# A change to a kernel

A Trainium2 kernel in raw Bass. Each change is traced through the code before it is run; then its result is given, and at the end why.

## The inputs

From the reference program:

~~~python
D_MODEL = 1024
BATCH = 1
SEQ = 512
DEPTH = 1
HEAD_DIM = 64
N_HEADS_A = 8
N_KV_A = 2
GROUP_A = N_HEADS_A // N_KV_A
WINDOW_A = 128
N_HEADS_B = 8
DILATED_PATTERNS = ((128, 1), (512, 4), (2048, 16))
WIDTH_A = N_HEADS_A * HEAD_DIM
WIDTH_B = N_HEADS_B * HEAD_DIM
D_MIX = WIDTH_A + WIDTH_B
KV_WIDTH_A = N_KV_A * HEAD_DIM
D_IN_PROJ = WIDTH_A + 2 * KV_WIDTH_A + 3 * WIDTH_B
N_BIAS_HEADS = N_HEADS_A + N_HEADS_B
NUM_BUCKETS = 32
MAX_DISTANCE = 1024
D_FF = 4 * D_MODEL
PLE_DIM = 256
EPS = 1e-6
NEG = -1e30
DEPTH_2 = 2
N_META = 16
GATE_CLAMP = 1.0 - 1e-6
CONV_DIM = D_MODEL // 2
CONV_K = 31
MLA_HEADS = D_MODEL // 128
Q_RANK = D_MODEL // 4
KV_RANK = D_MODEL // 8
NOPE_DIM = 64
ROPE_DIM = 32
V_DIM = 64
QK_DIM = NOPE_DIM + ROPE_DIM
ROPE_BASE = 10000.0
Q_BLOCK = 128
HGRN_HEADS = D_MODEL // 256
HGRN_DK = 128
HGRN_DV = (D_MODEL // 2) // HGRN_HEADS
HGRN_CHUNK = 64
D_FF_2 = 4 * D_MODEL
N_BRANCH = 3
N_IN = int(sum(SPLIT_SIZES))
_drawn_inputs = setup_inputs
def setup_inputs(seed=0):
    out = dict(first_inputs(seed))
    for name, value in second_inputs(seed + 1).items():
        if name != "x":
            out[name + "_2"] = value
    return out
def setup_inputs(seed=0):
    import zlib
    import numpy as np
    out = dict(_drawn_inputs(seed))
    spreads = {}
    factors = {'sink_a': 8.0,
     'g_out_a': 4.893,
     'g_out_b': 5.034,
     'g_post_mix': 3.495,
     'g_pre_mlp': 4.073,
     'g_post_mlp': 4.344,
     'b_ple_gate': 8.0,
     'g_post_ple': 4.83,
     'conv_b_2': 6.826,
     'conv_ln_b_2': 21.618,
     'q_a_norm_g_2': 8.0,
     'kv_a_norm_g_2': 3.826,
     'q_norm_g_2': 8.0,
     'k_norm_g_2': 8.0,
     'conv_ln_g_2': 3.756,
     'hgrn_lb_logits_2': 3.297,
     'hgrn_norm_g_2': 3.998}
    for name, (base, spread) in spreads.items():
        noise = np.random.default_rng([zlib.crc32(name.encode()), seed]).standard_normal(out[name].shape)
        drawn = base * np.exp(spread * noise) if base else spread * noise
        out[name] = jnp.asarray(drawn.astype(out[name].dtype))
    for name, factor in factors.items():
        out[name] = (out[name] * factor).astype(out[name].dtype)
    return out
~~~

## The kernel

This version passes the check below. Parts that the changes do not touch are left out, as marked.

~~~python
from contextlib import ExitStack, contextmanager
import numpy as np
import concourse.bass as bass
from concourse import mybir
F32 = mybir.dt.float32
F32R = mybir.dt.float32r
U8 = mybir.dt.uint8
ACT = mybir.ActivationFunctionType
ALU = mybir.AluOpType
AX = mybir.AxisListType.X
P = 128
D = 1024
KD = D // P
S = 512
META = 16
T = S + META
EPS = 1e-6
NEG = -1e30
CH = 8 * P
STAGE = 2
RING = 2
AHEAD = 2
DH = 64
WIN = 128
DILATED = ((128, 1), (512, 4), (2048, 16))
QB = S // P
REL = 1024
BW = 896
FF_GROUPS = 4
V1 = {}
_at = 0
for _name, _n in (("g_pre_mix", 8), ("g_out", 8), ("g_post_mix", 8), ("g_pre_mlp", 8), ("g_post_mlp", 8),
                  ("b_gate", 8), ("g_post_ple", 8)):
    V1[_name] = _at
    _at += _n
V1_COLS = _at
ATT_UNITS = 2 + 4 * 4
N1_CHUNKS = ATT_UNITS + KD + 16 * FF_GROUPS + KD + 2
LAYERS = 2
TAPS = 31
CONV_TILES = 4
HEADS_G = 4
GCH = 128
CHUNKS_G = S // GCH
CLAMP = 1.0 - 1e-6
LEVELS = 7
BASE = 3
PAIR_LEVELS = range(BASE, LEVELS + 1)
QK = 96
NOPE = 64
ROPE = 32
T2_TILES = 6
QT = 5
V2 = {}
_at = 0
for _name, _n in (("norm1", 8), ("conv_w", TAPS * CONV_TILES), ("conv_b", 4), ("ln_g", 4), ("ln_b", 4), ("q_a", 2),
                  ("kv_a", 1), ("q_norm", 1), ("k_norm", 1), ("k_nope", 1), ("lb0", 4), ("lb1", 4), ("second", 1), ("hgrn_g", 4),
                  ("norm2", 8)):
    V2[_name] = _at
    _at += _n
# ... lines 61 to 66 stand in the diff
def first_pair(layer, group=0):
    return PAIRS * (sum(HALVED[:layer]) + group)
AHEAD_OF_GROUPS = {1: (0,), 3: (1,), 5: (2,), 6: (3, 4)}
SPLIT_ORDER = [m + half * PAIRS for m in range(PAIRS) for half in range(2)]
HEAD_TILES = 32
FILL_LEVEL = 3
FILL_KEYS, FILL_UPDATE, FILL_OUTPUT, FILL_SUMS, FILL_SPREAD, FILL_LAST = 3, 2, 4, 4, 3, 1
LATENT_SETUP = 18
Q_SUM, K_SUM = 48, 24
PIECES = 2
ZA_PLACES = ((1, 1), (1, 2), (1, 3), (2, 2))
ZC_PLACES = ((2, 1), (2, 3), (3, 2))
FILL_BEFORE, FILL_BESIDE, FILL_BEHIND = (2, 2), (2, 1), (1, 2)
LOOPS = {
    "attention": {"bw_in0": 32, "bw_in1": 32, "eT_ready0": 9, "eT_ready1": 9, "exp_ready": 4, "max_ready": 4, "o_done": 4,
        "o_free": 4, "qk_lead": 4, "qk_split": 6, "scores_done0": 8, "scores_done1": 8, "scores_free0": 8,
        "scores_free1": 8, "stage_full0": 32, "stage_full1": 32, "tr_done0": 9, "tr_done1": 9, "unit_done0": 2,
        "unit_done1": 2, "unit_free0": 2, "unit_free1": 2, "value_ready": 1, "w_split": 4},
    "ff": {"hid_ready": 8, "lead_ready": 8, "stage_full0": 128, "stage_full1": 128, "unit_done0": 8, "unit_done1":
        8, "unit_free0": 8, "unit_free1": 8, "w_split": 16, "x_ready": 8},
}
class Counts:
    def __init__(self, eng):
        self.eng, self.seen, self.loops = eng, {}, []
    def next(self, sem, by=1):
        self.seen[sem.name] = self.seen.get(sem.name, 0) + by
        return self.now(sem)
    def now(self, sem):
        value = self.seen.get(sem.name, 0)
        for reg, per in self.loops:
            if per.get(sem.name, 0):
                value = reg * per[sem.name] + value
        return value
    @contextmanager
    def loop(self, count, per):
        before = dict(self.seen)
        with self.eng.Fori(0, count) as reg:
            self.loops.append((reg, per))
            yield reg
            self.loops.pop()
        for name, value in self.seen.items():
            once, begun = value - before.get(name, 0), before.get(name, 0)
            assert once in (0, per.get(name, 0)), f"{name}: {once} an iteration, not {per.get(name, 0)}"
            self.seen[name] = begun + count * per.get(name, 0)
class Tokens:
    def __init__(self, start, count, parts):
# ... lines 113 to 123 left out
def program(nc, xT, pT, metaT, w, w_down, w_mla, vec1, vec2, table, onehot, addmask, sink, rotary, folding, causal, pairs, out):
    ctx = ExitStack()
    with ctx:
        def sb(name, shape, dt=F32):
            return ctx.enter_context(nc.sbuf_tensor(name, shape, dt))
        def sem(name):
            return ctx.enter_context(nc.semaphore(name))
# ... lines 131 to 150 left out
        stage = at("stage", [STAGE, CH])
# ... lines 152 to 276 left out
        kk, pre, suf, fsig, vT, gs, oT, qfull = W1
        qg = [W2[6], W2[7]]
# ... lines 279 to 308 left out
        stage_full = [sem(f"stage_full{j}") for j in range(STAGE)]
        stage_free = [sem(f"stage_free{j}") for j in range(STAGE)]
        w_lead_ready = sem("w_lead_ready")
        w_split = sem("w_split")
        whole_ready = sem("whole_ready")
        lead_ready = sem("lead_ready")
        vec_in = sem("vec_in")
        x_in = [sem(f"x_in{k}") for k in range(KD)]
        rest_in = sem("rest_in")
        bias_in = sem("bias_in")
        brow_ready = sem("brow_ready")
        brow_out = sem("brow_out")
        bw_in = [sem(f"bw_in{j}") for j in range(2)]
        consts = sem("consts")
        unit_done = [sem(f"unit_done{b}") for b in range(2)]
        unit_free = [sem(f"unit_free{b}") for b in range(2)]
        sq_ready = sem("sq_ready")
        sums_done = sem("sums_done")
        last_square = sem("last_square")
        tile_square = sem("tile_square")
        tile_sums = sem("tile_sums")
        third_done = sem("third_done")
        ple_kept = sem("ple_kept")
        rms_ready = sem("rms_ready")
        inv_ready = sem("inv_ready")
        spread_done = sem("spread_done")
        ff_lead = sem("ff_lead")
        raw_lead = sem("raw_lead")
        x_ready = sem("x_ready")
        sum_ready = sem("sum_ready")
        u_ready = sem("u_ready")
        h_ready = sem("h_ready")
        m_ready = sem("m_ready")
        pt_lead = sem("pt_lead")
        pt_ready = sem("pt_ready")
        m_zero = sem("m_zero")
        hid_ready = sem("hid_ready")
        gate_ready = sem("gate_ready")
        value_ready = sem("value_ready")
        qk_lead = sem("qk_lead")
        qk_split = sem("qk_split")
        s_done = [sem(f"scores_done{b}") for b in range(2)]
        s_free = [sem(f"scores_free{b}") for b in range(2)]
        tr_done = [sem(f"tr_done{b}") for b in range(2)]
        eT_ready = [sem(f"eT_ready{b}") for b in range(2)]
        max_ready = sem("max_ready")
# ... lines 355 to 361 stand in the diff
        on_ready = sem("on_ready")
        oT_ready = [sem(f"oT_ready{b}") for b in range(2)]
        out_done = sem("out_done")
        consts2_in = sem("consts2_in")
        layer_begun = sem("layer_begun")
        hc_padded = sem("hc_padded")
        lb_max_ready = sem("lb_max_ready")
        lb_exp_ready = sem("lb_exp_ready")
        sig_ready = sem("sig_ready")
        conv_ready = sem("conv_ready")
        centred = sem("centred")
        ln_ready = sem("ln_ready")
        lnsig_ready = sem("lnsig_ready")
        c_ready = sem("c_ready")
        mean_done = sem("mean_done")
        csq_ready = sem("csq_ready")
        cqsum_ready = sem("cqsum_ready")
        lnsums_done = sem("lnsums_done")
        lnspread_done = sem("lnspread_done")
        za_ready = sem("za_ready")
        za_whole = sem("za_whole")
        zc_whole = sem("zc_whole")
        gt_ready = sem("gt_ready")
        za_lead = sem("za_lead")
        zc_lead = sem("zc_lead")
        zb_lead = sem("zb_lead")
        y_ready = sem("y_ready")
        mix_lead = sem("mix_lead")
        mix_ready = sem("mix_ready")
        f_sig = sem("f_sig")
        q_ready = sem("q_ready")
        v_ready = sem("v_ready")
        vtok_ready = sem("vtok_ready")
        level_ready = sem("level_ready")
        pair_done = [sem(f"pair_done{b}") for b in range(2)]
        pair_free = [sem(f"pair_free{b}") for b in range(2)]
        a_ready = sem("a_ready")
        kfull_ready = sem("kfull_ready")
        kft_done = sem("kft_done")
        kft_ready = sem("kft_ready")
        upd_done = sem("upd_done")
        state_ready = sem("state_ready")
        go_done = sem("go_done")
        go_copied = sem("go_copied")
        gss_done = sem("gss_done")
        vtr_done = sem("vtr_done")
        zc_ready = sem("zc_ready")
        mlaw_in = [sem(f"mlaw_in{b}") for b in range(2)]
        qk_raw = sem("qk_raw")
        qk_ready = sem("qk_ready")
        vt_ready = sem("vt_ready")
        c_done = [sem(f"causal_done{b}") for b in range(2)]
        c_free = [sem(f"causal_free{b}") for b in range(2)]
        qmax_ready = sem("qmax_ready")
        qexp_ready = sem("qexp_ready")
        ctr_done = [sem(f"ctr_done{b}") for b in range(2)]
        cT_ready = [sem(f"cT_ready{b}") for b in range(2)]
        co_done = sem("co_done")
# ... lines 420 to 426 stand in the diff
        d_split = sem("d_split")
        d_done = sem("d_done")
        d_taken = sem("d_taken")
        d_copied = sem("d_copied")
        d_split1 = sem("d_split1")
        squared = sem("squared")
        sum_raw = sem("sum_raw")
        part_lead = sem("part_lead")
        block_ready = sem("block_ready")
        sums_ready = sem("sums_ready")
        passed = sem("passed")
        T0 = Tokens(0, S, 1)
        T1 = Tokens(META, S, 1)
        def psum_of(b, tok, m=P):
            return ps[0:m, 2 * b:2 * b + tok.parts, 0:tok.width]
        T2 = Tokens(0, T, 2)
        def norm1_gain(layer, k):
            c = V2["norm1"] + k
            return v2all[:, layer, c:c + 1]
        def kept_tokens(layer):
            return T2 if layer < LAYERS - 1 else T1
        ATT_PER, FF_PER = (LOOPS[x] for x in ("attention", "ff"))
        def step_count(pair, step):
            return STEPS * pair + step + 1
        def rest_count(pair, step):
            return (STEPS - 1) * pair + step + (step == 0)
        def tiles4(x):
            return x.rearrange("p (k m) -> p k m", m=P)
        sum_bank = tiles4(ps[:, 7, :])
        def step_source(pair, step):
            if step == 1:
                return sum_bank
            if step in (4, 5):
                return tiles4(s3raw[:, :] if step == 4 else s4raw[:, :])
            return tiles4(dstage[:, pair % 2, {0: 0, 2: 0, 3: 1, 6: 3}[step], :])
        def level_blocks(x, size, half):
            cols = T if 2 * size <= META else S
            return x[:, 0:cols].rearrange("p (n two b) -> p n two b", two=2, b=size)[:, :, half, :]
        def level_total(x, size, half):
            v = level_blocks(x, size, half)
            return v[:, :, size - 1:size].to_broadcast([P, v.shape[1], size])
        HEADS = ((True, 0), (True, 1), (False, 0), (False, 1))
        def key_blocks(banded, b):
            return range(max(0, b - 1), min(QB, b + 2)) if banded else range(QB)
        def weights_of(hd, b):
            first = int(HEADS[hd][0])
# ... lines 473 to 485 left out
        def _(sp):
# ... lines 487 to 493 left out
            with sp.Fori(1, (N1_CHUNKS + N2_CHUNKS + AHEAD) // STAGE) as i:
                for j in range(STAGE):
                    sp.wait_ge(stage_free[j], i)
                    sp.dma_start(stage[:, j, :], w[bass.ds(STAGE * i + j, 1)].rearrange("o p n -> p (o n)")).then_inc(stage_full[j], 16)
        @block.gpsimd
        def _(pool):
# ... lines 500 to 514 left out
            def rest_of_chunk(j, pieces=1, lead=None, rest=None):
                lead, dst = (wh[:, j, :], wl[:, j, :]) if lead is None else (lead, rest)
                pool.wait_ge(w_lead_ready, n.next(w_lead_ready))
                for piece in range(pieces):
                    cols = slice(piece * D // pieces, (piece + 1) * D // pieces)
                    rest = pool.tensor_tensor(dst[:, cols], stage[:, j, cols], lead[:, cols].bitcast(F32), ALU.subtract)
                rest.then_inc(w_split, 1)
                pool.drain().then_inc(stage_free[j], 1)
            def rest_of_weights(count, pieces=1):
                with n.loop(count // 2, {w_lead_ready.name: 2}):
                    for j in range(2):
                        rest_of_chunk(j, pieces)
            def rest_of_step(pair, step):
                if step == 1:
                    return
                pool.wait_ge(d_lead, step_count(pair, step))
                pool.tensor_tensor(tiles4(dl[step][:, :]), step_source(pair, step), tiles4(dh[step][:, :].bitcast(F32)),
                                   ALU.subtract).then_inc(d_split, 1)
            rest_of_weights(ATT_UNITS + KD, PIECES)
            rest_of_chunk(0, PIECES, lead=wxh, rest=wxl)
            for j in (1, 0):
                rest_of_chunk(j, PIECES)
            pool.wait_ge(tile_sums, 1)
            rest_of_chunk(1, PIECES, lead=wxh, rest=wxl)
            for j in range(2):
                rest_of_chunk(j)
            pool.memset(amat, 0.0)
            pool.memset(atail, 0.0)
            pool.drain().then_inc(consts, 1)
            for dst, src in ((trig, rotary), (triT, causal), (fold[:, :], folding), (pairf, pairs), (v2all[:, :, :], vec2)):
                pool.dma_start(dst, src).then_inc(consts2_in, 16)
            for half in range(2):
                rest_of_chunk(half)
                pool.memset(M[:, half * PAIRS:(half + 1) * PAIRS, META:], 0.0).then_inc(m_zero, 1)
            rest_of_weights(16 * FF_GROUPS - 8)
            rest_of_chunk(0)
            rest_of_chunk(1, lead=wxh, rest=wxl)
            for j in range(2):
                rest_of_chunk(j)
            for k in range(KD):
                pool.wait_ge(lead_ready, (2 + FF_GROUPS) * KD + k + 1)
                pool.tensor_tensor(Ul1[:, k, META:], H[:, k, META:], Uh[:, k, META:].bitcast(F32), ALU.subtract).then_inc(u_ready, 1)
            rest_of_chunk(0, lead=wxh, rest=wxl)
            rest_of_chunk(1)
            rest_of_weights(KD - 2)
            for layer in range(LAYERS):
# ... lines 561 to 567 stand in the diff
                        rest_of_step(first_pair(layer), step)
                for g in range(HALVED[layer]):
                    first = first_pair(layer, g)
                    for u in range(KD):
                        rest_of_chunk(u % STAGE)
                        if g == 0 and u in (2, 3):
                            rest_of_step(first, u + 3)
                    for p in range(PAIRS - (g == HALVED[layer] - 1)):
                        for step in range(STEPS):
                            rest_of_step(first + p + 1, step)
                if HALVED[layer] < FF_GROUPS:
                    rest_of_weights(16)
        @block.tensor
        def _(pe):
            n = Counts(pe)
            at = {"chunk": 0, "unit": 0, "parts": 0}
            def split_chunk(halves=None):
                slot = at["chunk"] % STAGE
                at["chunk"] += 1
                pe.wait_ge(w_split, n.next(w_split))
                lead, rest = (wh[:, slot, :], wl[:, slot, :]) if halves is None else halves
                return [[half[:, j * P:(j + 1) * P] for half in (lead, rest)] for j in range(8)]
            def unit_steps(weights, acts, tok):
                b = at["unit"] % 2
                at["unit"] += 1
                pe.wait_ge(unit_free[b], n.next(unit_free[b]))
                for k, (wt, a) in enumerate(zip(weights, acts)):
                    for h in range(tok.parts):
                        mm = pe.matmul(ps[:, 2 * b + h, 0:tok.width], wt, tok.part(a, h), start=(k == 0), stop=(k == len(acts) - 1))
                    if k == len(acts) - 1:
                        mm.then_inc(unit_done[b], 1)
                    yield k
            def split_steps(weights, acts, tok, ready=None, halfway=None, bank=None):
                if bank is None:
                    b = at["unit"] % 2
                    at["unit"] += 1
                    pe.wait_ge(unit_free[b], n.next(unit_free[b]))
                    bank, done = 2 * b, unit_done[b]
                else:
                    done = third_done
                for k, ((w_lead, w_rest), (a_lead, a_rest)) in enumerate(zip(weights, acts)):
                    if ready is not None:
                        pe.wait_ge(ready, n.next(ready))
                    if halfway is not None and k == 4:
                        halfway()
                    for h in range(tok.parts):
# ... lines 614 to 723 left out
            def heads(following):
                nothing = iter(())
                phase(0, 2, unit_of_block(), new=3)
                phase(1, 3, unit_of_block() if following else nothing, lambda: transpose_values(vbT), new=1)
                values_copied()
                phase(2, 0 if following else None, unit_of_block() if following else nothing, new=1 if following else 0)
                phase(3, 1 if following else None, unit_of_block() if following else nothing, new=1 if following else 0)
# ... lines 731 to 880 left out
            def recurrence_units(kept):
                for _ in range(4 * (HEADS_G - 1)):
# ... lines 883 to 887 left out
            for layer in range(LAYERS):
# ... lines 889 to 903 left out
                    mm = pe.matmul(ps[:, 4 + half, 0:T2.width], lnmean[:, :], T2.part(oT, half), start=True, stop=True)
                mm.then_inc(mean_done, 1)
                split_project(U2k, T2, 1)
                pe.wait_ge(csq_ready, n.next(csq_ready))
                pe.wait_ge(cqsum_ready, n.next(cqsum_ready))
                pe.sem_inc(passed, 1)
                for j, src in enumerate((ckvsq, cqsq[0], zsq[0])):
                    if j == 2:
                        pe.wait_ge(sum_ready, n.next(sum_ready))
                    for i in range(T2.tiles):
                        mm = pe.matmul(ps[0:T2.rows, 6, (2 - j) * T2_TILES + i:(2 - j) * T2_TILES + i + 1], src[:, i * T2.rows:(i + 1) * T2.rows],
                                       ones[:, 0:1], start=(i == 0), stop=(i == T2.tiles - 1))
                for i in range(T2.tiles):
                    mm = pe.matmul(ps[0:T2.rows, 6, 18 + 2 * i:20 + 2 * i], ropesq[:, i * T2.rows:(i + 1) * T2.rows],
                                   ones[NOPE:QK, 0:2], start=(i == 0), stop=(i == T2.tiles - 1))
                mm.then_inc(lnsums_done, 1)
                split_unit(split_chunk(), U2k, T2, halfway=lambda: spread_into(4, T2, 0).then_inc(lnspread_done, 1))
                spread_into(6, T2, 1, waits=False).then_inc(lnspread_done, 1)
                pe.wait_ge(ln_ready, n.next(ln_ready))
                spread_into(4, T2, 2, waits=False).then_inc(lnspread_done, 1)
                steps = recurrence_units(kept)
                def fill(count):
                    for _ in range(count):
                        next(steps)
                def recur():
                    for level in PAIR_LEVELS:
                        fill(FILL_LEVEL)
                        if level == BASE:
                            pe.wait_ge(v_ready, n.next(v_ready))
                        if level == 5:
                            for c in range(CHUNKS_G):
                                mm = pe.transpose(ps[:, 7, c * GCH:(c + 1) * GCH], vT[:, c * GCH:(c + 1) * GCH], ident[:, :])
                            mm.then_inc(vtr_done, 1)
                        pair_products(level)
                    fill(FILL_KEYS)
                    pe.wait_ge(vtok_ready, n.next(vtok_ready))
                    pe.wait_ge(kfull_ready, n.next(kfull_ready))
                    pe.sem_inc(passed, 1)
                    pe.transpose(ps[0:META, 6, 0:P], vT[:, S:T], ident[:, :])
                    for c in range(CHUNKS_G):
                        mm = pe.transpose(ps[:, 7, c * GCH:(c + 1) * GCH], kfull[:, c * GCH:(c + 1) * GCH], ident[:, :])
                    mm.then_inc(kft_done, 1)
                    fill(FILL_UPDATE)
                    pe.wait_ge(kft_ready, n.next(kft_ready))
                    for c in range(CHUNKS_G):
                        mm = pe.matmul(ps[:, 6, c * GCH:(c + 1) * GCH], kft[:, c, :], vtok[:, c, :], start=True, stop=True)
# ... lines 950 to 955 stand in the diff
                        dst = ps[:, 7, cols] if c < CHUNKS_G else ps[:, 6, 96:96 + META]
                        inner = amat[:, c, :] if c < CHUNKS_G else atail
                        mm = pe.matmul(dst, vtok[0:rows, c, :], inner, start=True, stop=(c == 0))
                        if c > 0:
                            mm = pe.matmul(dst, state[:, c, :], qfull[:, cols], start=False, stop=True)
                    mm.then_inc(go_done, 1)
                    fill(FILL_SUMS)
                    pe.wait_ge(go_copied, n.next(go_copied))
                    for i in range(T2.tiles):
                        mm = pe.matmul(ps[0:T2.rows, 6, 112 + i:113 + i], gsq[:, i * T2.rows:(i + 1) * T2.rows], ones[:, 0:1],
                                       start=(i == 0), stop=(i == T2.tiles - 1))
                    mm.then_inc(gss_done, 1)
                    fill(FILL_SPREAD)
                    pe.wait_ge(inv_ready, n.next(inv_ready))
                    for i in range(T2.tiles):
                        dst = ps[:, 7, i * T2.rows:(i + 1) * T2.rows] if i < T2.tiles - 1 else ps[:, 6, P:P + T2.rows]
                        mm = pe.matmul(dst, inverses[0:T2.rows, 0, i:i + 1].to_broadcast([T2.rows, P]), ident[0:T2.rows, 0:T2.rows],
                                       start=True, stop=True)
                    mm.then_inc(spread_done, 1)
                    fill(FILL_LAST)
                pe.wait_ge(c_ready, n.next(c_ready))
                pe.sem_inc(passed, 1)
                for _ in range(HEADS_G):
                    recur()
                def causal_score(hd, i):
                    if i < QT - 1:
                        b = i % 2
                        pe.wait_ge(c_free[b], n.next(c_free[b]))
                        pe.matmul(ps[:, 4 + b, 0:(i + 1) * P], qh_of[hd][:, i * P:(i + 1) * P],
                                  kh_of[hd][:, 0:(i + 1) * P], start=True, stop=True).then_inc(c_done[b], 1)
                        return
                    for b in range(2):
                        pe.wait_ge(c_free[b], n.next(c_free[b]))
                        pe.matmul(ps[0:META, 4 + b, 0:T2.width], qh_of[hd][:, S:T], T2.part(kh_of[hd], b),
                                  start=True, stop=True).then_inc(c_done[b], 1)
                def causal_transpose(hd, i):
                    tb = (hd * QT + i) % 2
                    rows = P if i < QT - 1 else META
                    e = exps_of(hd, i)
                    pe.wait_ge(qexp_ready, n.next(qexp_ready))
                    pe.sem_inc(passed, 1)
                    for j in range(i + 1):
                        keys = P if j < QT - 1 else META
                        mm = pe.transpose(ps[0:keys, TRB[tb], j * rows:(j + 1) * rows], e[:, j * P:j * P + keys], ident[0:rows, 0:rows])
                    mm.then_inc(ctr_done[tb], 1)
                def causal_weigh(pair, hd, i):
# ... lines 1002 to 1050 left out
                def latent_units():
# ... lines 1052 to 1055 left out
                    for pair in range(4):
                        yield from split_steps(split_chunk(), U2k, kept)
                        tiles = split_chunk()
                        if pair == 0:
                            pe.wait_ge(zc_ready, n.next(zc_ready, HEADS_G))
# ... lines 1061 to 1117 left out
        def _(act):
            n = Counts(act)
            at = {"unit": 0, "chunk": 0}
# ... lines 1121 to 1124 left out
            def split_weights(lead=None):
                slot = at["chunk"] % STAGE
                at["chunk"] += 1
# ... lines 1128 to 1336 left out
            def heads(t, following):
                def new_queries():
                    if following:
                        query_leads(qa2)
                    copy_values(vb)
                    if following:
# ... lines 1343 to 1345 left out
                for b in phase(0, lambda: evacuate(vbT, T0, ready=value_ready), True):
                    exp_block(1, b)
                    if b == 0 and following:
# ... lines 1349 to 1351 left out
                for b in phase(2, (lambda: query_leads(qb2)) if following else nothing, False):
                    exp_block(3, b)
                    if b == 0 and following:
                        load_biases(1, (2 * t + 10, 2 * t + 11))
                    if not following:
# ... lines 1357 to 1359 left out
                for b in phase(3, (lambda: key_leads(kb2)) if following else nothing, following):
                    if following:
# ... lines 1362 to 1451 left out
            for layer in range(LAYERS):
# ... lines 1453 to 1482 left out
                def queries(h):
                    evacuate(qg[h % 2], T2, ready=q_ready, split=True)
# ... lines 1485 to 1514 left out
                def fill(count):
                    for _ in range(count):
                        at["tile"] += 1
                        tile, own = at["tile"], HEAD_TILES * (HEADS_G - 1)
                        if tile <= own and tile % KD == 0:
                            h, kind = (tile // KD - 1) // 4 + 1, (tile // KD - 1) % 4
                            if kind == 0:
                                forget()
                            elif kind == 1:
                                queries(h)
                            else:
                                keep_sigmoid(Hs[6] if kind == 2 else Hs[5])
                        elif tile > own and tile % 8 == 4:
                            take()
                        elif tile > own and tile % 8 == 0:
                            used_up()
# ... lines 1531 to 1533 left out
                def recur(h):
# ... lines 1535 to 1560 left out
                    fill(FILL_LAST)
# ... lines 1562 to 1565 left out
                for h in range(HEADS_G):
                    recur(h)
                load_pair(1)
                lead_of_output(HEADS_G - 1)
# ... lines 1570 to 1662 left out
                def fill(count):
                    for _ in range(count):
                        next(steps)
# ... lines 1666 to 1716 left out
        def _(dve):
# ... lines 1718 to 1727 left out
            def times(dst, a, b):
                return dve.scalar_tensor_tensor(dst, a, 1.0, b, ALU.mult, ALU.mult)
# ... lines 1730 to 1920 left out
            def pair_of_tiles(dst, pair, p, tok, following, done_tile=None):
                width = tok.count // 2
                main, side, other = 4 + pair % 2, 6, 5 - pair % 2
                for step in range(STEPS):
# ... lines 1925 to 1935 left out
                    if following and step == (2, 1, 0, 0)[p]:
                        first_sums(pair + 1)
                    if following and step == (4, 2, 1, 1)[p]:
                        rest_of_first_sum(pair + 1)
                    if following and step == (4, 2, 2, 2)[p]:
                        second_sum(pair + 1)
                    if following and step == (6, 4, 4, 4)[p]:
# ... lines 1943 to 2086 left out
            def heads(t, following):
                dve.wait_ge(bw_in[1], n.next(bw_in[1], 32))
                phase(0, t, 2, t, late=lambda: key_rests(kb2, kbl, 1))
                if following:
# ... lines 2091 to 2170 left out
            def base_inverse_of_sums():
                size, i = 2 ** (BASE - 1), BASE % 2
                dve.reciprocal(level_blocks(lq[i], size, 0), level_blocks(suf, size, 0))
            def base_inverse_of_prefixes():
                size, i = 2 ** (BASE - 1), BASE % 2
                dve.reciprocal(level_blocks(lk[i], size, 1), level_blocks(pre, size, 1))
            def level_operands(level, h):
                size, i = 2 ** (level - 1), level % 2
                times(level_blocks(lq[i], size, 1), level_blocks(qg[h % 2], size, 1), level_blocks(pre, size, 1))
                times(level_blocks(lk[i], size, 0), level_blocks(kk, size, 0), level_blocks(suf, size, 0))
                if level == BASE:
                    times(level_blocks(lq[i], size, 0), level_blocks(lq[i], size, 0), level_blocks(qg[h % 2], size, 0))
                    times(level_blocks(lk[i], size, 1), level_blocks(lk[i], size, 1), level_blocks(kk, size, 1))
                dve.drain().then_inc(level_ready, 1)
            def level_up(level):
                size = 2 ** (level - 1)
                times(level_blocks(suf, size, 0), level_blocks(suf, size, 0), level_total(pre, size, 1))
                dve.drain()
                times(level_blocks(pre, size, 1), level_blocks(pre, size, 1), level_total(pre, size, 0))
# ... lines 2190 to 2201 left out
            for layer in range(LAYERS):
# ... lines 2203 to 2211 left out
                def scaled_values(t):
                    dve.wait_ge(sig_ready, n.next(sig_ready))
                    times(relu[:, t, :], relu[:, t, :], rstd[:, :])
# ... lines 2215 to 2236 left out
                for pair in range(2):
# ... lines 2238 to 2253 left out
                    plus(oT if pair == 0 else qfull, za[:, 2 * pair, :], za[:, 2 * pair + 1, :])
                dve.drain()
                plus(oT, oT, qfull).then_inc(conv_ready, 1)
# ... lines 2257 to 2266 left out
                def prepare_decays():
                    dve.tensor_scalar(pre, kk, CLAMP, -1.0, ALU.min, ALU.mult)
                    dve.drain()
                    dve.tensor_scalar(pre, pre, 1.0, None, ALU.add)
# ... lines 2271 to 2279 left out
                dve.memset(suf, 1.0)
# ... lines 2281 to 2301 left out
                output_gates()
                level_operands(BASE, 0)
                level_up(BASE)
                at["tile"] = 0
                def fill(count):
                    for _ in range(count):
                        at["tile"] += 1
                        tile, own = at["tile"], HEAD_TILES * (HEADS_G - 1)
                        if tile <= own and tile % KD == 0:
                            kind = (tile // KD - 1) % 4
                            if kind < 2:
                                take()
                            elif kind == 2:
                                values()
                            else:
                                output_gates()
                        elif tile > own and tile % 4 == 0:
                            m = (tile - own) // 4 - 1
                            b, done = take()
                            dve.wait_ge(unit_done[b], done)
                            dve.tensor_tensor(kept.of(acc[:, m, :]), psum_of(b, kept), kept.of(acc[:, m, :]), ALU.mult).then_inc(unit_free[b], 1)
                def rest_of_output(h):
                    dve.wait_ge(zc_lead, n.next(zc_lead))
                    less(zcl[:, h, :], zc[:, h, :], zch[:, h, :].bitcast(F32)).then_inc(zc_ready, 1)
                def beside(h, place):
                    if h == 0:
                        if place == 0:
                            dve.wait_ge(lnsig_ready, n.next(lnsig_ready))
                        dve.scalar_tensor_tensor(za[:, place, :], za[:, place, :], col2("ln_b", place), zsq[place],
                                                 ALU.add, ALU.mult).then_inc(za_whole, 1)
                    elif (h, place) in ZA_PLACES:
                        t = ZA_PLACES.index((h, place))
                        dve.wait_ge(za_lead, n.next(za_lead))
                        less(zal[:, t, :], za[:, t, :], zah[:, t, :].bitcast(F32)).then_inc(za_ready, 1)
                    elif (h, place) in ZC_PLACES:
                        rest_of_output(ZC_PLACES.index((h, place)))
                def recur(h):
                    following = h < HEADS_G - 1
                    fill(FILL_LEVEL)
                    for level in PAIR_LEVELS[1:]:
                        if level > BASE + 1:
                            select_pairs(level - 2)
                        level_operands(level, h)
                        level_up(level)
                        fill(FILL_LEVEL)
                        if level == 6:
# ... lines 2348 to 2361 stand in the diff
                    for c in range(1, CHUNKS_G):
                        dve.drain()
                        dve.scalar_tensor_tensor(state[:, c + 1, :], state[:, c, :], pre[:, (c + 1) * GCH - 1:(c + 1) * GCH],
                                                 ps[:, 6, c * GCH:(c + 1) * GCH], ALU.mult, ALU.add)
                    dve.drain().then_inc(state_ready, 1)
                    if following:
# ... lines 2368 to 2373 stand in the diff
                        base_inverse_of_sums()
                    else:
                        dve.scalar_tensor_tensor(kraw[NOPE:P], kraw[NOPE:P], v2[NOPE:P, V2["k_norm"]:V2["k_norm"] + 1], trig[NOPE:P],
                                                 ALU.mult, ALU.mult)
                        dve.tensor_scalar(qrot, trig, col2("q_norm"), QK ** -0.5, ALU.mult, ALU.mult)
                        dve.drain()
                    fill(FILL_SUMS)
                    invert(T2)
                    if following:
                        base_inverse_of_prefixes()
                        dve.drain()
                        level_operands(BASE, h + 1)
                    fill(FILL_SPREAD)
                    dve.wait_ge(spread_done, n.next(spread_done))
                    whole = (T2.tiles - 1) * T2.rows
                    dve.scalar_tensor_tensor(oT[:, 0:whole], oT[:, 0:whole], col2("hgrn_g", h), ps[:, 7, 0:whole], ALU.mult, ALU.mult)
                    dve.scalar_tensor_tensor(oT[:, whole:T], oT[:, whole:T], col2("hgrn_g", h), ps[:, 6, P:P + T - whole], ALU.mult, ALU.mult)
# ... lines 2391 to 2399 stand in the diff
                    recur(h)
                rest_of_output(HEADS_G - 1)
                def masked_scores(hd, i):
                    e = exps_of(hd, i)
                    if i < QT - 1:
                        b, wd = i % 2, (i + 1) * P
                        dve.wait_ge(c_done[b], n.next(c_done[b]))
                        dve.scalar_tensor_tensor(e[:, 0:wd], ps[:, 4 + b, 0:wd], qscale[:, hd, i:i + 1], triT[:, S - i * P:S + P],
                                                 ALU.mult, ALU.add).then_inc(c_free[b], 1)
                        return
                    for b in range(2):
                        dve.wait_ge(c_done[b], n.next(c_done[b]))
                        dve.scalar_tensor_tensor(T2.part(e, b), ps[0:META, 4 + b, 0:T2.width], qscale[0:META, hd, i:i + 1],
                                                 triT[0:META, b * T2.width:(b + 1) * T2.width],
                                                 ALU.mult, ALU.add).then_inc(c_free[b], 1)
                def causal_maximum(hd, i):
                    e = exps_of(hd, i)[:, 0:min((i + 1) * P, T)]
                    rows = P if i < QT - 1 else META
                    dve.tensor_reduce(qmax[0:rows, hd, i:i + 1], e, AX, ALU.max, negate=True).then_inc(qmax_ready, 1)
                def copy_causal(hd, i):
                    if (hd * QT + i) % 2 == 1:
                        copy_causal_tile(dve, n, i)
                def causal_outputs(hd, at_col):
                    dve.wait_ge(qexp_ready, n.next(qexp_ready, QT))
                    dve.reciprocal(qinv[:, hd, 0:QT - 1], qden[:, hd, 0:QT - 1])
                    dve.reciprocal(qinv[0:META, hd, QT - 1:QT], qden[0:META, hd, QT - 1:QT])
                    dve.drain()
                    dve.wait_ge(co_done, n.next(co_done))
                    cols = bass.ds(at_col + hd * DH, DH)
                    dve.tensor_tensor(otok2[:, 0:QT - 1, cols], ps[:, 6, 0:(QT - 1) * DH].rearrange("p (b d) -> p b d", d=DH),
                                      qinv[:, hd, 0:QT - 1].unsqueeze(2).to_broadcast([P, QT - 1, DH]), ALU.mult)
                    dve.tensor_scalar(otok2[0:META, QT - 1, cols], ps[0:META, 6, (QT - 1) * DH:QT * DH],
                                      qinv[0:META, hd, QT - 1:QT], None, ALU.mult)
                    dve.drain().then_inc(co_free, 1)
                def turned_queries(hd):
                    b, done = take()
                    n.next(qk_raw, 1 if hd == 0 else 2)
                    dve.wait_ge(unit_done[b], done)
                    dve.wait_ge(qk_raw, n.now(qk_raw))
                    dve.tensor_tensor(T2.of(qh_of[hd]), psum_of(b, T2), T2.of(qrot), ALU.mult).then_inc(unit_free[b], 1)
                def head_inverses():
                    dve.wait_ge(rms_ready, n.next(rms_ready))
                    dve.reciprocal(kscale[0:T2.rows], kroots[0:T2.rows])
                    dve.reciprocal(qscale[:, :, 0:QT - 1], qroots[:, :, 0:QT - 1])
                    dve.reciprocal(qscale[0:META, :, QT - 1:QT], qroots[0:META, :, QT - 1:QT])
# ... lines 2445 to 2509 left out
                def fill(count):
                    for _ in range(count):
                        next(steps)
# ... lines 2513 to 2590 left out
def layout_second(a):
    ring_chunks, head_chunks, down_chunks = [], [], []
    for l in range(LAYERS):
# ... lines 2594 to 2602 left out
        for h in range(1, HEADS_G):
# ... lines 2604 to 2710 left out
~~~

## The check

Each version is built for the chip and then run in the instruction-level simulator with its race detector on. The run must end, and the outputs must be finite and agree with the reference within bounds. A version can fail by a data race, a semaphore race, a deadlock, NaN or inf, wrong values, a read of memory that it has not written, or a refusal by the build. The simulator fills memory that was never written with NaN and refuses most reads of bytes that still belong to an earlier tile. The race detector takes semaphore waits and drains, with what follows from them, as order. Queue order serves between TensorE's matmuls and transposes, except in the row-tile case below; on another engine it does not order a compute instruction's write after an earlier compute instruction's read, whatever the distance. It also counts as data races, when nothing orders them, two engines on one PSUM bank and 32-partition quadrant, reads included; two matmuls from different row tiles of one tiling mode into one bank and quadrant; and two Pool instructions in which different Q7 cores both read or both write the same 16 partitions, the cores being counted from each operand's start partition. A wait on an engine's compute instruction covers its earlier compute instructions. Most reads of SBUF or PSUM bytes last written under another tensor's name are refused, padding included.

## Change 1, to the kernel above

~~~diff
--- before.py
+++ after.py
@@ -61,6 +61,7 @@
 V2_COLS = _at
 HALVED = (FF_GROUPS - 1, FF_GROUPS)
 N2_OTHER = 8 + 24 + 4 + 16 + 12 + 8
+HEADS_FROM = 24
 N2_CHUNKS = sum(N2_OTHER + 8 * g + 16 * (FF_GROUPS - g) for g in HALVED)
 STEPS = 7
 PAIRS = KD // 2
@@ -355,7 +356,7 @@
         exp_ready = sem("exp_ready")
         o_done = sem("o_done")
         o_free = sem("o_free")
-        r8_ready = sem("r8_ready")
+        qfull_ready = sem("qfull_ready")
         osq_ready = sem("osq_ready")
         osq_part = sem("osq_part")
         osq_whole = sem("osq_whole")
@@ -420,7 +421,7 @@
         co_free = sem("co_free")
         ztail_done = sem("ztail_done")
         zb_ready = sem("zb_ready")
-        m_done = sem("m_done")
+        suf_ready = sem("suf_ready")
         d_full = [sem(f"d_full{i}") for i in range(2)]
         d_raw = sem("d_raw")
         d_lead = sem("d_lead")
@@ -561,7 +562,18 @@
                 pool.wait_ge(layer_begun, n.next(layer_begun))
                 pool.sem_inc(passed, 1)
                 pool.memset(hc[:, :, 0:TAPS - 1], 0.0).then_inc(hc_padded, 1)
-                rest_of_weights(N2_OTHER - KD, PIECES)
+                rest_of_weights(HEADS_FROM + 2, PIECES)
+                done = HEADS_FROM + 2
+                for h in range(HEADS_G):
+                    for chunk in range(done, HEADS_FROM + 4 * h + 3):
+                        rest_of_chunk(chunk % STAGE, PIECES)
+                    done = HEADS_FROM + 4 * h + 3
+                    pool.wait_ge(kfull_ready, n.next(kfull_ready))
+                    pool.tensor_tensor(qfull, qg[h % 2], pre, ALU.mult).then_inc(qfull_ready, 1)
+                    if h < HEADS_G - 1:
+                        pool.memset(suf, 1.0).then_inc(suf_ready, 1)
+                rest_of_chunk(done % STAGE, PIECES)
+                rest_of_weights(N2_OTHER - KD - done - 1, PIECES)
                 for m in range(KD):
                     rest_of_chunk(m % STAGE)
                     for step in AHEAD_OF_GROUPS.get(m, ()):
@@ -950,6 +962,7 @@
                     mm.then_inc(upd_done, 1)
                     fill(FILL_OUTPUT)
                     pe.wait_ge(a_ready, n.next(a_ready))
+                    pe.wait_ge(qfull_ready, n.next(qfull_ready))
                     pe.wait_ge(state_ready, n.next(state_ready))
                     for c in range(CHUNKS_G + 1):
                         rows, cols = (GCH, slice(c * GCH, (c + 1) * GCH)) if c < CHUNKS_G else (META, slice(S, T))
@@ -2348,14 +2361,11 @@
                             select_tails()
                             beside(h, 0)
                     times(kfull[:, 0:S], kk[:, 0:S], suf[:, 0:S]).then_inc(kfull_ready, 1)
-                    times(qfull, qg[h % 2], pre)
                     select_pairs(LEVELS - 1)
                     beside(h, 1)
                     select_pairs(LEVELS)
                     dve.drain().then_inc(a_ready, 1)
                     fill(FILL_KEYS)
-                    if following:
-                        dve.memset(suf, 1.0)
                     beside(h, 2)
                     dve.wait_ge(upd_done, n.next(upd_done))
                     dve.tensor_copy(state[:, 1, :], ps[:, 6, 0:GCH])
@@ -2368,6 +2378,7 @@
                         prepare_keys(h + 1)
                     beside(h, 3)
                     if following:
+                        dve.wait_ge(suf_ready, n.next(suf_ready))
                         prepare_decays()
                     fill(FILL_UPDATE + FILL_OUTPUT)
                     if following:
@@ -2391,9 +2402,11 @@
                     if following:
                         dve.drain().then_inc(v_ready, 1)
                         times(zc[:, h, :], oT, gs).then_inc(zc_whole, 1)
+                        dve.drain()
+                    fill(FILL_LAST)
+                    if following:
                         level_up(BASE)
-                    fill(FILL_LAST)
-                    if not following:
+                    else:
                         dve.drain()
                         times(zc[:, h, :], oT, gs).then_inc(zc_whole, 1)
                 for h in range(HEADS_G):
~~~

### Trace

1. Hunks in order.
   - HEADS_FROM = 24 is added.
   - `r8_ready` becomes `qfull_ready`, and `m_done` becomes `suf_ready`.
   - Pool's run of N2_OTHER - KD chunks is cut up. Each head gets a wait on `kfull_ready`, the product into `qfull`, and for heads 0 to 2 a memset of `suf`.
   - PE waits `qfull_ready` before the output products.
   - DVE loses the `qfull` product and the `suf` memset, and gains a wait on `suf_ready` before `prepare_decays()`.
   - At the head's end DVE gets a drain, and `level_up(BASE)` moves behind `fill(FILL_LAST)`.

2. Chunk count and slot parity. N2_OTHER = 8+24+4+16+12+8 = 72, so the old run was 64 chunks. The new one starts with 26 (13 trips of 2, ending after slot 1).
   - h=0: range(26,27), slot 0.
   - h=1: 27 to 30, slots 1,0,1,0.
   - h=2: 31 to 34. h=3: 35 to 38, ending with done = 39.
   - Then slot 39%2 = 1, then `rest_of_weights(24)` from slot 0.

   The sum is 26+1+4+4+4+1+24 = 64, with slots alternating throughout. PIECES = 2 is kept everywhere. The loop's assertion allows `w_lead_ready` 2 per trip, and nothing else is counted inside it.

3. Does Pool's wait close a cycle with PE's weights? Fills per head are 5 levels x 3 = 15, then 3+2+4+4+3+1 = 17, together 32 steps, which is 4 chunks of 8. That matches HEAD_TILES. PE's pair products before `kfull` need steps up to 32h+15, so two chunks of head h. FILL_KEYS, FILL_UPDATE and FILL_OUTPUT take it to step 24, the third chunk. If the recurrence begins at chunk 24, Pool has split 24+4h+3 chunks before waiting, exactly enough up to PE's new wait. The fourth chunk is needed at step 25, behind that wait, when Pool is free again.

4. Is 24 the true start? The layout lines are left out. The constants admit 8 convolution, 4 latent, 4 first-head and 8 gate chunks before it. Then 12 head chunks and 4 mixing chunks (8 units of four tiles at `tile > own`) fill the recurrence to 40. The remaining 24 plus 8 reach 72. This is consistent, though not printed.

5. Can Pool be stuck on its third chunk for want of ACT's lead? PE needs that same chunk at step 17, before its wait on `a_ready` and `qfull_ready`. ACT therefore had to supply it without the output products in the old kernel too. For SP, refilling the stage slot of chunk 27 needs chunk 25 released and chunk 28 needs 26, both behind Pool before the first wait. Chunk 29 needs 27, released after `kfull_ready` 1, which does not depend on it. No cycle appears.

6. Inputs of the Pool product. `pre` was last written by `level_up(7)`, and DVE issues it before `times(kfull[:, 0:S], ...).then_inc(kfull_ready, 1)`. A wait on that instruction covers the earlier writes. `qg[h % 2]` was read by DVE's `level_operands` after `q_ready`, also earlier. Both operands are SBUF fp32 with T columns from partition 0, and Pool may multiply them. All Pool operands here start at partition 0, so cores do not mix.

7. Is `qg[h % 2]` overwritten too soon? ACT's `queries(2)` is at tile 48, in head 1, and writes `qg[0]` last read by Pool in head 0. The evacuation follows PE's unit of tile 48, and PE had passed `qfull_ready` 1 in head 0. `queries(3)` at tile 80 likewise follows `qfull_ready` 2.

8. `qfull` as destination. PE reads it in `pe.matmul(dst, state[:, c, :], qfull[:, cols], ...)` before `go_done` and `spread_done`. DVE waits `spread_done` of head h before it can issue the next `kfull_ready`, so Pool's next write is ordered after PE's reads. The convolution's `plus(... qfull ...)` is DVE work before the first `kfull_ready` of the layer. PE's wait replaces the coverage that `a_ready` once gave, one wait per head against one increment.

9. `suf`. Its last reader in a head is the `kfull` product, whose completion Pool awaits. DVE's next uses, `base_inverse_of_sums()` and the BASE operands among them, come after `dve.wait_ge(suf_ready, ...)`. Between them stand pair selection, `beside`, the state updates (reading `pre`) and `prepare_keys`. The body of the last is left out; its name and the old placement show no use of `suf`. Increments are 3 a layer and waits are 3 a layer.

10. `pre` rewritten by `prepare_decays()` while Pool reads it? The `suf_ready` increment sits on the memset after Pool's product, and a wait on it covers the earlier instruction. Head 3 has neither memset nor `prepare_decays`. Layer 1 begins behind PE, which waited for `qfull_ready`, and DVE waits `spread_done` in head 3.

11. The end of the head. FILL_LAST reaches tile 32, where kind = (4-1)%4 = 3 calls `output_gates()`, writing `gs`. The preceding `times(zc[:, h, :], oT, gs)` reads `gs`, a write after read on one queue. Formerly the drain inside `level_up` separated them; the new `dve.drain()` does so now. The last head keeps its drain before the product.

12. `level_up(BASE)` after the fill: the BASE operands were issued earlier with their own drain, so its writes to `suf` and `pre` follow those reads. The next `level_operands(4)` comes after three fills with no DVE work (tiles 1 to 3), the same adjacency as the first head, where `level_up(BASE)` directly precedes `recur(0)`. PE's BASE products need `level_ready` and `v_ready`, given earlier.

13. Are the removed semaphores used elsewhere? No printed line names `r8_ready` or `m_done`; the left-out ones cannot be checked. The semaphore total is unchanged. `kfull_ready` now has two waiters and one incrementing engine, which meets no ambiguity.

14. Weighing: the riskiest new access is Pool's read of `pre` and memset of `suf` beside DVE. `kfull_ready` closes it before and `suf_ready` after. The `gs` reuse is closed by the new drain, and the chunk schedule fits through step 24 exactly. The residue is in unseen lines: the start chunk and `prepare_keys`. The forecast is a pass.

Verdict before the run: it passes the check (chance of passing: 86 in 100).

### Result

The version passed the check. It also gave the right result on a Trainium2 chip.

## Why change 1 passed

A near version failed with a data race:

~~~text
RaceCondition: Single-core race (core 0)
WRITE(arena_72) without proper synchronization with prior op READ(arena_72) which is DVE instruction #749, but this WRITE is only synchronized with DVE instructions through #748.
Prior Instruction I-22542 : DVE TensorScalarPtr out=[dt.float32@arena_72_set+14784:[[26044, 128], [1, 528]]] in=[dt.float32@arena_72_set+7392:[[26044, 128], [1, 528]], 1, dt.float32@arena_72_set+6864:[[26044, 128], [1, 528]]] op0=AluOpType.mult reverse0=False op1=AluOpType.mult reverse1=False apply_transpose=False is_tensor_scalar_addr=False is_scalar_tensor_tensor=True is_tensor_tensor_scan=False negate_second_output=False  update:S[zc_whole]++1
[cut]
~~~

From that version to this one:

~~~diff
--- before.py
+++ after.py
@@ -2403,4 +2403,5 @@
                         dve.drain().then_inc(v_ready, 1)
                         times(zc[:, h, :], oT, gs).then_inc(zc_whole, 1)
+                        dve.drain()
                     fill(FILL_LAST)
                     if following:
~~~

The riskiest place is the end of each following head. There, `times(zc[:, h, :], oT, gs)` reads `gs`, and `fill(FILL_LAST)` then reaches tile 32, 64 or 96. There `kind` is 3, and `output_gates()` prepares the next gates.

By the stated check, queue order on the Vector engine does not order a write after an earlier read. The old order had `level_up(BASE)` in between, and its body holds `dve.drain()`. Moving that call behind the fill removes this separation, and the new `dve.drain()` restores it.

The near version lacks only that line. Its message names DVE #749, a read with `update:S[zc_whole]++1`. This is the product into `zc`, and the later write is synchronized only through #748. The inputs at offsets 7392 and 6864 are 528 apart, one T-wide tile, in agreement with `gs, oT` standing next to each other in `W1`. The message as cut names neither the writer nor its bytes, so `output_gates()` writing `gs` is the likely partner.

The Pool handoff also holds. `kfull_ready` precedes the product and the memset of `suf`, PE waits on `qfull_ready`, and `suf_ready` precedes `prepare_decays()`.

The trace in hindsight. Step 11 decided it: it found the `gs` reuse at tile 32, the drain lost with `level_up(BASE)` and the new drain that replaces it, as the near run bears out. The recounts agree: 64 Pool chunks, 32 steps a head, 24 steps up to PE's new wait, and three `suf_ready` increments a layer. Step 4 inferred start chunk 24 from constants. Step 9 assumed that `prepare_keys` leaves `suf` alone, and step 13 left open whether the left-out lines use the renamed semaphores. The pass shows no deadlock or race from these in this build, though it does not print those lines.

To carry over. When a helper with a drain inside is moved past other work on the Vector engine, check which earlier read that drain separated from the next write to the same tile, and what orders the pair now.
